# A change to a kernel

A Trainium2 kernel in raw Bass. Each change is traced through the code before it is run; then its result is given, and at the end why.

## The inputs

From the reference program:

~~~python
D_MODEL = 2048
BATCH = 1
SEQ = 512
DEPTH = 1
MEM_LEN = 256
EPS = 1e-6
HG_HEADS = 6
HG_DK = 128
HG_DV = 128
HG_WIDTH = HG_HEADS * HG_DK
HG_CHUNK = 64
DIL_GROUPS = ((128, 1), (512, 4), (2048, 16))
DIL_HEADS_PER_GROUP = 4
DIL_HEADS = DIL_HEADS_PER_GROUP * len(DIL_GROUPS)
DIL_HEAD_DIM = 64
DIL_WIDTH = DIL_HEADS * DIL_HEAD_DIM
DIL_QBLOCK = 128
ALIBI_MAX = 8.0
MEM_HEADS = 4
MEM_HEAD_DIM = 128
MEM_WIDTH = MEM_HEADS * MEM_HEAD_DIM
N_BRANCH = 3
MIX_WIDTH = HG_WIDTH + DIL_WIDTH + MEM_WIDTH
N_IN = 5 * HG_WIDTH + 3 * DIL_WIDTH + MEM_WIDTH + N_BRANCH * D_MODEL
PEER_HEADS = 8
PEER_NKEYS = 128
PEER_N_EXPERTS = PEER_NKEYS * PEER_NKEYS
PEER_HALF = 128
PEER_QDIM = 2 * PEER_HALF
PEER_TOPK = 16
PEER_TBLOCK = 64
kernel_name = "hybrid_hgrn2_dilated_mem_peer_encoder"
_drawn_inputs = setup_inputs
def setup_inputs(seed: int = 0) -> dict:
    key = jax.random.key(seed)
    ks = jax.random.split(key, 20)
    f32 = jnp.float32
    def nrm(k, shape, scale):
        return jax.random.normal(k, shape, f32) * scale
    D = D_MODEL
    return {
        "x": nrm(ks[0], (BATCH, SEQ, D), 1.0),
        "mem": nrm(ks[1], (BATCH, MEM_LEN, D), 1.0),
        "g_mix": 1.0 + nrm(ks[2], (DEPTH, D), 0.02),
        "w_in": nrm(ks[3], (DEPTH, D, N_IN), D ** -0.5),
        "b_gate": nrm(ks[4], (DEPTH, N_BRANCH * D), 0.02),
        "lb_fwd_logits": nrm(ks[5], (DEPTH + 1, HG_WIDTH), 0.1),
        "lb_bwd_logits": nrm(ks[6], (DEPTH + 1, HG_WIDTH), 0.1),
        "g_hgrn": 1.0 + nrm(ks[7], (DEPTH, HG_DV), 0.02),
        "w_mem_kv": nrm(ks[8], (DEPTH, D, 2 * MEM_WIDTH), D ** -0.5),
        "g_mem": 1.0 + nrm(ks[9], (DEPTH, D), 0.02),
        "w_up": nrm(ks[10], (DEPTH, MIX_WIDTH, D), MIX_WIDTH ** -0.5),
        "w_out": nrm(ks[11], (DEPTH, D, D), D ** -0.5),
        "g_ffn": 1.0 + nrm(ks[12], (DEPTH, D), 0.02),
        "w_peer_q": nrm(ks[13], (DEPTH, D, PEER_HEADS * PEER_QDIM), D ** -0.5),
        "peer_sub_keys": nrm(ks[14], (DEPTH, 2, PEER_NKEYS, PEER_HALF), PEER_HALF ** -0.5),
        "peer_u": nrm(ks[15], (DEPTH, PEER_N_EXPERTS, D), D ** -0.5),
        "peer_v": nrm(ks[16], (DEPTH, PEER_N_EXPERTS, D), 0.5),
        "g_final": 1.0 + nrm(ks[17], (D,), 0.02),
    }
def setup_inputs(seed=0):
    import zlib
    import numpy as np
    out = dict(_drawn_inputs(seed))
    spreads = {}
    factors = {'b_gate': 5.08, 'g_hgrn': 14.327, 'g_mem': 7.655, 'g_final': 7.988, 'g_ffn': 3.147}
    for name, (base, spread) in spreads.items():
        noise = np.random.default_rng([zlib.crc32(name.encode()), seed]).standard_normal(out[name].shape)
        drawn = base * np.exp(spread * noise) if base else spread * noise
        out[name] = __import__('jax').numpy.asarray(drawn.astype(out[name].dtype))
    for name, factor in factors.items():
        out[name] = (out[name] * factor).astype(out[name].dtype)
    return out
~~~

## The kernel

This version passes the check below. Parts that the changes do not touch are left out, as marked.

~~~python
from contextlib import ExitStack
import concourse.bass as bass
from concourse import mybir
ALU = mybir.AluOpType
ACT = mybir.ActivationFunctionType
F32 = mybir.dt.float32
F32R = mybir.dt.float32r
U32 = mybir.dt.uint32
I32 = mybir.dt.int32
AX_X = mybir.AxisListType.X
P = 128
D = 2048
KT = D // P
T = 512
# ... lines 15 to 24 left out
NK = 128
LEVELS = [64, 32, 16, 8, 4, 2, 1]
HT = 8
HW = HT * P
DMW = T + 3 * P
# ... lines 30 to 45 left out
C_OUT = C_UP + KT
C_PQ = C_OUT + KT
C_U = C_PQ + 2 * PH
C_V = C_U + NK
# ... lines 50 to 58 stand in the diff
PAIRS_FROM = U_1 + U_2 + 2
PAIRS = (NK - PAIRS_FROM) // 2
SEVEN = ["11", "s2", "12", "s3", "s1", "22", "s4"]
TH = T // 2
# ... lines 63 to 66 left out
C_ID, C_ONE, C_DM = 0, P, 2 * P
# ... lines 68 to 78 left out
class Steps:
    def __init__(self, sem, names, base=0):
        self.sem, self.names, self.n = sem, list(names), len(names)
        self.where = {s: k + 1 for k, s in enumerate(self.names)}
# ... lines 83 to 88 left out
    def at(self, name, it=0):
        return it * self.n + (self.base + self.where[name])
    def wait(self, eng, name, it=0):
        eng.wait_ge(self.sem, self.at(name, it))
# ... lines 93 to 103 left out
def mem_names():
    u = [(h, tt) for h in range(MH) for tt in range(TT)]
    pe = [f"vt{h}" for h in range(MH)] + [f"sc{h}{tt}" for h, tt in u[:2]]
    for k, (h, tt) in enumerate(u):
# ... lines 108 to 114 left out
    for k, (h, tt) in enumerate(u):
        dve += steps(("rc", "sp"), k + 1) + [f"ev{h}{tt}"] + ([f"ov{h - 1}"] if h and tt == 0 else [])
        dve += steps(("mx", "nm"), k + 2)
    return pe, dve + [f"ov{MH - 1}"], [f"ex{h}{tt}" for h, tt in u]
# ... lines 119 to 128 stand in the diff
    return [e for what, e in GATHERS.get(q - ROW_LAG, []) if what == "row"]
T_READY = [8, 10, 12]
SCATTERS = [(tt, TOPK * h + k) for h in range(PH) for tt in range(TG) for k in range(TOPK)]
def key_tiles(g, tt):
# ... lines 133 to 153 left out
def hg_names():
    dve = ["par", "f0", "f1", "k0", "k1", "ks", "vn", "sc0", "sc1", "t00", "t01", "a0"]
# ... lines 156 to 176 left out
def encoder_block_kernel(nc, x_t, mem_t, const, level_mask, params, sub_keys_t,
                         w_kv, w_in, w_up, w_out, w_pq, w_u, w_v, out_t):
    ctx = ExitStack()
    with ctx:
        def sb(name, shape, dt=F32):
            return ctx.enter_context(nc.sbuf_tensor(name, shape, dt))
        def sem(name):
            return ctx.enter_context(nc.semaphore(name))
        def dram(name, shape):
            return nc.dram_tensor(name, shape, F32, kind="Internal").ap()
        gate_dram = dram("gate_scratch", [N_GATE, P, T])
        mix_dram = dram("mix_scratch", [KT, P, T])
        res_dram = dram("residual_scratch", [KT, P, T])
# ... lines 190 to 195 stand in the diff
        xhi = sb("x_hi", [P, KT, T], F32R)
        xlo = sb("x_lo", [P, KT, T], F32R)
        early_a = sb("early_mix_or_gates", [P, 2, T])
        early_b = sb("early_mix_or_one_hots", [P, 6, T])
        def early(k):
            return early_a[:, k] if k < 2 else early_b[:, k - 2]
        cst = sb("constants", [P, NCONST])
        lmask = sb("level_masks", [P, 7, P], I32)
        prm = sb("parameters", [P, NPRM])
        lbt = sb("lower_bounds", [P, HG, 4])
        small = sb("small", [P, 160])
# ... lines 207 to 209 left out
        ident = cst[:, C_ID:C_ID + P]
# ... lines 211 to 215 left out
        psum = ctx.enter_context(nc.psum_tensor("banks", [P, 8, T], F32))
        bank = [psum[:, b] for b in range(8)]
        y_sparse = psum[:, 4:8].rearrange("p a b -> p (a b)")
# ... lines 219 to 254 left out
        gates_added = [sem(f"gates_added{t}") for t in range(TG)]
        gelu_out = [sem(f"gelu_out{b}") for b in range(2)]
        residual_in = sem("residual_in")
        gates_read = [sem(f"gate_matrix_in{b}") for b in range(2)]
        gelu_in = [sem(f"gelu_in{b}") for b in range(4)]
        hid_product = sem("hid_product")
        hid_hi = sem("hid_hi")
        hid_lo = sem("hid_lo")
        y_added = sem("y_added")
        result_out = sem("result_out")
        v_moved = [sem(f"v_moved{b}") for b in range(4)]
        sparse_index = sem("sparse_index")
# ... lines 267 to 272 stand in the diff
        t_hi = sem("quarter_sum_hi")
        t_lo = sem("quarter_sum_lo")
        pair_sum = sem("pair_weight_sum")
        pair_hi = sem("pair_hi")
# ... lines 277 to 304 left out
        def square_slot(r, k, width):
            if k < KT - 1 and r < 2:
                return bank[2 + k % 4][:, 0:width]
            return nsq[:, k % 2, 0:width]
# ... lines 309 to 394 left out
        sel = a(3, TT, P)
# ... lines 396 to 398 left out
        tab = cst[:, C_DM:C_DM + 3 * DMW]
        i16 = tab[:, 0:128].bitcast(U32).rearrange("p (a b c) -> p a b c", a=TT, b=2)
        i16f = tab[:, 128:256].rearrange("p (a b c) -> p a b c", a=TT, b=2)
        best = tab[:, 256:320].rearrange("p (a b) -> p a b", a=TT)
        pos = tab[:, 320:384].bitcast(U32).rearrange("p (a b) -> p a b", a=TT)
        phi = tab[:, 384:448].bitcast(U32).rearrange("p (a b) -> p a b", a=TT)
        plo = tab[:, 448:512].bitcast(U32).rearrange("p (a b) -> p a b", a=TT)
        phif = tab[:, 512:576].rearrange("p (a b) -> p a b", a=TT)
        plof = tab[:, 576:640].rearrange("p (a b) -> p a b", a=TT)
        bsum = tab[:, 768:800]
        brcp = tab[:, 800:832]
        skt = tab[:, 1024:1024 + 2 * NK].rearrange("p (a b) -> p a b", a=2)
        eg = qpt
# ... lines 412 to 414 left out
        for n in ("t2", "t1", "t4"):
            operand_t[n] = [nc.alloc_sbuf_tensor_at(f"{n}_{part}", [P, HT, TH], F32R,
                                                    offset=arena_at + 4 * (a.at + k * HT * TH))
                            for k, part in enumerate(("hi", "lo"))]
            summed_t[n] = [a(HT, TH) for _ in range(2)]
        z75 = carve(a.at + TG * T, 2, TH)
        sums = {n: v.rearrange("p a b -> p (a b)").rearrange("p (k e) -> p k e", e=P) for n, v in
                (("s2", early_a[:]), ("s3", early_b[:, 0:2]), ("s1", early_b[:, 4:6]))}
        sums["s4"] = sums["s2"]
        t3_parts = [tab[:, 0:4 * TH].rearrange("p (k t) -> p k t", k=4),
                    early_b[:, 2:4].rearrange("p a b -> p (a b)").rearrange("p (k t) -> p k t", k=4)]
        z6_c11 = cst[:, C_SCAN:C_SCAN + 2 * TH].rearrange("p (z t) -> p z t", z=2)
        first_product = tab[:, 3 * TD:3 * TD + TH]
        quads = eg.rearrange("p a b -> p (a b)").rearrange("p (h c t) -> p c h t", h=2, c=2)
        a = Area(2 * T)
        yv = a(KT, T)
        rows = a(ROW_BUFS, D)
        htmp = lmask[:].rearrange("p a b -> p (a b)").bitcast(F32)[:, 0:2 * TD].rearrange("p (u t) -> p u t", u=2)
        gsb = early_b[:].rearrange("p a b -> p (a b)").rearrange("p (r j t) -> p r j t", r=2, j=4)
        agb = tab[:, 0:4 * TD].rearrange("p (a b) -> p a b", a=4)
        saved = rows[:, 0]
        per_token = [tab[:, 4 * TD + P * k:4 * TD + P * k + P] for k in range(5)]
# ... lines 437 to 442 stand in the diff
        one_over_d, epsilon = small[:, 74:75], small[:, 75:76]
        dsl = small[:, 8:14]
        dmx, dnm, ddd, ded, dsum = ([small[:, 80 + 32 * u + 4 * k:83 + 32 * u + 4 * k] for u in range(2)]
                                    for k in range(5))
        dzs, dw = (small[:, 16 + 4 * k:19 + 4 * k] for k in range(2))
        dmm, dz, drz = (small[:, 44 + k:45 + k] for k in range(3))
        hpar = small[:, 56:60]
        hdec = small[:, 60:68].rearrange("p (d t) -> p d t", d=2)
        bgc = small[:, 68:74].rearrange("p (u b) -> p u b", u=2)
        lbs = small[:, 80:160]
# ... lines 453 to 456 left out
        def operand_number(i, u, name):
            return 28 * i + (7 * u + SEVEN.index(name) + 1)
        def operand_slot(u, name):
            return (7 * u + SEVEN.index(name)) % 4
# ... lines 461 to 465 left out
        def _(sp):
# ... lines 467 to 475 left out
            row_pieces = v_rows.rearrange("(jb jl i) (kt d) -> jb kt i jl d", jl=HT, i=P, d=P)
# ... lines 477 to 529 left out
            assert m == 2 * C_U and p == 2 * NK
# ... lines 531 to 534 left out
            stream_values(w_v, 2 * C_V)
        @block.gpsimd
        def _(pool):
            def low_halves(first, end):
                with pool.Fori(first // 4, end // 4) as i:
                    for s in range(4):
                        pool.wait_ge(w_hi_made, 4 * i + (s + 1))
                        nc.gpsimd.tensor_tensor(wlo[s][:], raw[s][:], whi[s][:], ALU.subtract).then_inc(w_lo_made, 1)
            def odd_tiles(r, src, his, lows):
                for k in range(1, KT, 2):
                    norm[r][0].wait(pool, f"hi{k}")
                    odd_low[r].done(nc.gpsimd.tensor_tensor(lows[:, k], src[:, k], his[:, k], ALU.subtract), f"lo{k}")
# ... lines 547 to 550 left out
            odd_tiles(2, y, xhi, xlo)
            low_halves(2 * C_PQ + 4, 2 * (C_U + PAIRS_FROM))
            gate_values = gates_dram.rearrange("j i (t o) -> (j i t) o", o=1)
            def add_gate(tt, e):
                if tt == 0 and e == 0:
                    pool.wait_ge(sparse_index, N_INDEX)
                    pool.wait_ge(gates_zeroed, 16 * NK // HT)
                if e % TOPK == 0 and e:
                    pool.wait_ge(gates_added[tt], 16 * e)
                nc.gpsimd.indirect_dma_start(gate_values, bass.IndirectOffsetOnAxis(gate_index[:, tt, e:e + 1], 0),
                                             sel[:, 2, tt, e:e + 1], None, compute_op=ALU.add)\
# ... lines 562 to 586 stand in the diff
                    pool.wait_ge(w_hi_made, m + 1)
# ... lines 588 to 594 stand in the diff
            def round_half(q, s, first=False):
                act.wait_ge(w_loaded[s], 16 * q + 16)
                if not first:
                    act.wait_ge(half_done, 4 * q + (s - 3))
                A.activation(whi[s][:], raw[s][:], ACT.Copy).then_inc(w_hi_made, 1)
# ... lines 600 to 611 left out
            act.dma_start(lmask[:], level_mask).then_inc(masks_in, 16)
            act.sem_inc(acc_free, 2)
            act.sem_inc(acc2_free, 2)
            for s_ in (*gate_out, dil_out, hg_out, *gelu_out):
# ... lines 616 to 620 left out
            def square_tile(r, src, k, width):
# ... lines 622 to 624 left out
                A.activation(square_slot(r, k, width), src[:, k], ACT.Square).then_inc(squared[r], 1)
            def norm_root(r, width):
# ... lines 627 to 653 left out
            for c in range(N_KV):
# ... lines 655 to 658 left out
                A.activation(kvm[:, c], acc[c % 2][:, 0:MEM], ACT.Copy).then_inc(acc_free, 1)
# ... lines 660 to 669 left out
            with act.Fori(0, N_MQ // 2) as i:
                for u in range(2):
                    ahead(C_MQ + u, i, 2, 0)
                    chunk_ready(C_MQ + u, i, 2)
                    A.activation(qm[:, 2 * i + u], acc[u][:], ACT.Copy).then_inc(acc_free, 1)
                    ahead(C_MQ + u, i, 2, 1)
            def gate_chunk_out(n, i, per, b, waited):
                act.wait_ge(gate_out[b], waited + 16)
                A.activation(gst[:, b], acc[n % 2][:], ACT.Copy).then_inc(acc_free, 1)
# ... lines 679 to 746 left out
            act.wait_ge(gates_zeroed, 16 * NK // HT)
            act.dma_start(early_a[:], mix_dram[0:2].rearrange("k p t -> p k t")).then_inc(mix_in[0], 16)
            act.dma_start(early_b[:], mix_dram[2:HT].rearrange("k p t -> p k t")).then_inc(mix_in[0], 16)
            def hg_head(p, v, last=False):
# ... lines 751 to 753 left out
                for c in range(N_HGC - 1):
# ... lines 755 to 758 left out
                    if c == 0:
                        hd.wait_iterations(act, i)
                        A.activation(hq, a_[:], ACT.Copy).then_inc(acc_free, 1)
                    elif c == 1:
                        A.activation(hv, a_[:], ACT.Copy).then_inc(acc_free, 1)
# ... lines 764 to 826 left out
            def mix_high(k):
# ... lines 828 to 831 left out
                A.activation(xhi[:, k], mix_tile(k), ACT.Copy).then_inc(mix_hi, 1)
# ... lines 833 to 862 left out
            for k in range(KT):
# ... lines 864 to 866 left out
                A.activation(xhi[:, k], merged[:, k], ACT.Copy).then_inc(merged_hi, 1)
# ... lines 868 to 895 left out
            def query_chunk(u, i):
                chunk_ready(C_PQ + u, i, 2)
                A.activation(qpt[:, u], acc[u][:], ACT.Copy).then_inc(acc2_free, 1)
# ... lines 899 to 911 left out
            def expert_chunk(c, i, per, beside=None, after=None, staging=eg):
# ... lines 913 to 920 left out
                act.wait_ge(gelu_out[u], i * (8 * per) + 16 * (c // 2) + 16)
# ... lines 922 to 924 left out
                act.dma_start(act_dram[i * per + c], staging[:, u]).then_inc(gelu_out[u], 16)
# ... lines 926 to 930 left out
            expert_chunk(1, 0, 2, staging=early_a)
            expert_chunks(2, U_1 - 2)
            tk.wait_iterations(act, PH)
            A.activation(sel[:, 2], sel[:, 2], ACT.Exp).then_inc(gate_exp, 1)
            expert_chunks(U_1, U_2)
            def operand_hi(i, u, name):
# ... lines 937 to 941 left out
                if isinstance(n, int) and n <= 4:
# ... lines 943 to 945 left out
                A.activation(whi[operand_slot(u, name)][:], operand_source(name), ACT.Copy).then_inc(pair_hi, 1)
            def last_chunk_ahead(c, names, beside=None):
# ... lines 948 to 951 left out
                act.wait_ge(gelu_out[c % 2], 16 * (c // 2) + 16)
                A.activation(eg[:, c % 2], acc[c % 2][:], ACT.Gelu).then_inc(acc2_free, 1)
                operand_hi(0, 0, names[1])
                act.wait_ge(acc2_free, 2 * PH + c + 3)
                act.dma_start(act_dram[c], eg[:, c % 2]).then_inc(gelu_out[c % 2], 16)
            def quarter_sums_hi():
                for k, n in enumerate(("t1", "t2", "t4")):
                    act.wait_ge(t_step, T_READY[k])
                    A.activation(operand_t[n][0][:], summed_t[n][1], ACT.Copy).then_inc(t_hi, 1)
            def third_sum_hi():
                act.wait_ge(half_done, 2 * (C_U + PAIRS_FROM) - 1)
                for k in range(2):
                    A.activation(xhi[:, 4 * k:4 * k + 4, TH:T], t3_parts[k], ACT.Copy).then_inc(t_hi, 1)
            quarter_sums_hi()
# ... lines 966 to 978 stand in the diff
                    load_gelu((k + 4) // 8, (k + 4) % 8)
            def value_hi(s):
                act.wait_ge(w_loaded[s], 16 * (2 * C_V // 4) + 16)
                act.wait_ge(pair_done, 7 * PAIRS - 3 + s)
                A.activation(whi[s][:], raw[s][:], ACT.Copy).then_inc(w_hi_made, 1)
            def load_residual(part):
                act.dma_start(yv[:, HT * part:HT * part + HT], res_dram[HT * part:HT * part + HT].rearrange("k p t -> p k t"))\
                    .then_inc(residual_in, 16)
            def pair(i, u, last=False):
# ... lines 988 to 994 left out
                if last:
                    for t in range(TG):
# ... lines 997 to 1001 left out
                A.activation(first_product, bank[4][:, 0:TH], ACT.Copy).then_inc(pair_copied, 1)
# ... lines 1003 to 1010 left out
                act.wait_ge(gelu_out[0], 64 * i + 16 * (PAIRS_FROM // 2 + u) + 16)
                gelu(quads[:, 0, 0], z6_c11[:, 1])
                if last:
# ... lines 1014 to 1016 left out
                    for k in range(2):
                        act.wait_ge(hid_product, k + 1)
# ... lines 1019 to 1039 left out
                gelu(eg.rearrange("p a b -> p (a b)")[:, TH:3 * TH], eg.rearrange("p a b -> p (a b)")[:, TH:3 * TH])
                act.wait_ge(pair_gelu, 12 * i + (3 * (u + 1) + 3))
                for b in range(2):
                    act.dma_start(act_dram[8 * i + (PAIRS_FROM + 2 * u + b)].rearrange("p (h t) -> p h t", h=2), quads[:, b])                        .then_inc(gelu_out[b], 16)
# ... lines 1044 to 1055 left out
            for b in range(2):
                act.wait_ge(gelu_out[b], 16 * (NK // 2) + 16)
            def sub_block(s, par, prepare, more):
                for x in range(KT):
                    if prepare and x in PREPARED_AT:
                        k = PREPARED_AT.index(x)
                        hidden(s + 1, k, 1 - par)
                        if k < 4:
                            load_gelu(s + 1, k + 4)
                        elif more:
                            load_gelu(s + 2, k - 4)
                        if more and k % 4 == 3:
                            load_gates(s + 2, k // 4)
# ... lines 1069 to 1075 stand in the diff
                            round_half((2 * C_V + KT * s + x + 4) // 4, (x + 4) % 4)
                        act.wait_ge(y_added, KT * s + x + 1)
                        square_tile(3, yv, x, T)
                    elif isinstance(s, int):
                        m = 2 * C_V + KT * s + x + 4
                        round_half(m // 4, m % 4)
                    else:
                        round_half((s - par) * 4 + m // 4, m % 4)
            with act.Fori(0, 7) as i:
                for par in range(2):
                    sub_block(2 * i + par, par, True, True)
# ... lines 1087 to 1090 left out
            for k in range(0, KT, 2):
                norm[3][1].wait(act, f"xn{k + 1}")
                act.dma_start(out_t[k:k + 2].rearrange("k p t -> p k t"), yv[:, k:k + 2]).then_inc(result_out, 16)
            act.wait_ge(result_out, 16 * (KT // 2))
        @block.vector
        def _(dve):
# ... lines 1097 to 1106 left out
            def sum_tile(r, k, width):
                dve.wait_ge(squared[r], k + 1)
                if k == 0:
                    V.tensor_copy(nrm[:, 0:width], square_slot(r, 0, width)).then_inc(summed[r], 1)
# ... lines 1111 to 1310 left out
            def hg_head(pair, v, last=False):
                i = 2 * pair + v
                hd.done(V.tensor_copy(hpar, lbt[:, i]), "par")
                for d in range(2):
                    dve.wait_ge(acc_free, pair * (2 * N_H) + (C_H + N_H * v + 2 + d + 3))
                    hd.wait(dve, "par", i)
# ... lines 1317 to 1349 left out
                for l in range(7):
# ... lines 1351 to 1356 left out
                    def half(ap, odd):
                        return ap.rearrange("p (m c) -> p m c", c=2 * L)[:, :, L * odd:L * odd + L]
# ... lines 1359 to 1412 left out
            def mix_low(k):
                dve.wait_ge(mix_hi, k + 1)
                V.tensor_tensor(xlo[:, k], mix_tile(k), xhi[:, k], ALU.subtract).then_inc(mix_lo, 1)
# ... lines 1416 to 1424 left out
            def merged_low(k):
                dve.wait_ge(merged_hi, k + 1)
                V.tensor_tensor(xlo[:, k], merged[:, k], xhi[:, k], ALU.subtract).then_inc(merged_lo, 1)
# ... lines 1428 to 1457 left out
            def residual_tile(u, i, last=False):
# ... lines 1459 to 1461 left out
                V.tensor_tensor(y[:, 2 * i + u], xres[:, u], acc[u][:], ALU.add).then_inc(out_read, 1)
                if not last:
                    dve.wait_ge(squared[2], 2 * i + (u + 1))
                    dve.wait_ge(summed[2], 2 * i + (u + 1))
                    V.tensor_tensor(nrm, nrm, square_slot(2, u, T), ALU.add).then_inc(summed[2], 1)
# ... lines 1467 to 1474 left out
            with dve.Fori(0, PH) as i:
# ... lines 1476 to 1513 left out
                tk.done(V.tensor_tensor(sel[:, 2, :, bass.ds(TOPK * i, TOPK)], best,
                                        best[:, :, 0:1].broadcast_to([P, TT, TOPK]), ALU.subtract), "sub")
# ... lines 1516 to 1521 left out
                for p, f in ((0, phif), (1, plof)):
# ... lines 1523 to 1530 left out
                    tk.done(V.reduce_sum(sel[:, p, :, bass.ds(TOPK * i, TOPK)], eq2, AX_X), f"out{p}")
            dve.wait_ge(gate_exp, 1)
            e = sel[:, 2].rearrange("p a (h k) -> p (a h) k", k=TOPK)
            V.reduce_sum(bsum, e, AX_X).then_inc(gate_soft, 1)
# ... lines 1535 to 1540 left out
                dve.wait_ge(sparse_index, n)
            index_step(1, V.tensor_tensor(hid_sparse, ident, iota, ALU.mult))
            index_step(2, V.reduce_sum(small[:, 79:80], hid_sparse, AX_X))
            for t in range(TG):
# ... lines 1545 to 1554 stand in the diff
            index_step(13, V.tensor_copy(v_index, hid_sparse))
            index_step(14, V.tensor_scalar(act_sparse, hid_sparse, float(T), small[:, 78:79], ALU.mult, ALU.add))
            index_step(15, V.tensor_copy(act_index, act_sparse))
            index_step(16, V.tensor_copy(gate_sparse, sel[:, 2, TT - 1]))
# ... lines 1559 to 1565 left out
            (h11, h12, h21, h22), (l11, l12, l21, l22) = ([quarter(v, a_, b) for a_ in range(2) for b in range(2)]
                                                          for v in (xhi, xlo))
            other = summed_t["t4"][0]
            quarter_step(V.tensor_tensor(other, l22, l12, ALU.subtract))
            for k, part in enumerate(t3_parts):
                four = slice(4 * k, 4 * k + 4)
                quarter_step(V.tensor_tensor(part, h22[:, four], h12[:, four], ALU.subtract))
                quarter_step(V.tensor_tensor(part, part, other[:, four], ALU.add))
            t1, t2, t4 = (summed_t[n][1] for n in ("t1", "t2", "t4"))
            quarter_step(V.tensor_tensor(other, l12, l11, ALU.subtract))
            quarter_step(V.tensor_tensor(t1, h12, h11, ALU.subtract))
            quarter_step(V.tensor_tensor(t1, t1, other, ALU.add))
            assert step[0] == T_READY[0]
            quarter_step(V.tensor_tensor(t2, h22, t1, ALU.subtract))
            quarter_step(V.tensor_tensor(t2, t2, l22, ALU.add))
            assert step[0] == T_READY[1]
            quarter_step(V.tensor_tensor(t4, h21, t2, ALU.subtract))
            quarter_step(V.tensor_tensor(t4, t4, l21, ALU.add))
            assert step[0] == T_READY[2]
            for k, n in enumerate(("t1", "t2", "t4")):
                dve.wait_ge(t_hi, k + 1)
                V.tensor_tensor(operand_t[n][1][:], summed_t[n][1], operand_t[n][0][:], ALU.subtract).then_inc(t_lo, 1)
            def third_sum_low():
                for k in range(2):
                    dve.wait_ge(t_hi, 4 + k)
                    V.tensor_tensor(xlo[:, 4 * k:4 * k + 4, TH:T], t3_parts[k], xhi[:, 4 * k:4 * k + 4, TH:T],
                                    ALU.subtract).then_inc(t_lo, 1)
# ... lines 1593 to 1610 left out
            def operand_lo(i, u, name):
                dve.wait_ge(pair_hi, operand_number(i, u, name))
                s = operand_slot(u, name)
                V.tensor_tensor(wlo[s][:], operand_source(name), whi[s][:], ALU.subtract).then_inc(pair_lo, 1)
# ... lines 1615 to 1622 left out
            def pair(i, u, last=False, between=lambda k: None):
# ... lines 1624 to 1627 left out
                def stored(b):
                    dve.wait_ge(gelu_out[b], 64 * i + 16 * (PAIRS_FROM // 2 + u) + 16)
                def add(out, x, banks):
                    V.tensor_tensor(out, x, banks, ALU.add).then_inc(pair_out, 1)
# ... lines 1632 to 1640 left out
                add(z6_c11, first_product.unsqueeze(1).broadcast_to([P, 2, TH]), both(5))
# ... lines 1642 to 1651 left out
                add(z75, z6_c11[:, 0:1].broadcast_to([P, 2, TH]), both(6))
                stored(1)
                result(2)
                add(quads[:, 1, 1], z75[:, 0], bank[6][:, TH:T])
# ... lines 1656 to 1662 left out
                    between(2)
                done(7)
                stored(0)
                add(eg.rearrange("p a b -> p (a b)")[:, TH:3 * TH].rearrange("p (z t) -> p z t", z=2), z75, both(7))
# ... lines 1667 to 1680 stand in the diff
                    product(0, 0)
                    product(0, 1)
                for k in ((), (0, 1), (2, 3, 4, 5))[part]:
                    low_part(0, k, 0)
                    product(0, k + 2)
            with dve.Fori(0, PAIRS // 4 - 1) as i:
                for u in range(4):
                    pair(i, u)
            for u in range(4):
# ... lines 1690 to 1709 stand in the diff
                    if s == 0 and x % HT == 0:
                        dve.wait_ge(residual_in, 16 * (x // HT) + 16)
                    if s < 15 and x in PREPARED_AT:
                        product(s + 1, PREPARED_AT.index(x))
                    dve.wait_ge(half_done, 2 * C_V + q + 1)
                    if s:
                        dve.wait_ge(y_added, q + 1 - KT)
                    if s == 15 and x == 0:
                        dve.wait_ge(sparse_turned, 1)
                        for k in range(KT):
                            ins = V.tensor_tensor(yv[:, k, TD:T], yv[:, k, TD:T],
# ... lines 1721 to 1727 stand in the diff
                        add_row(e)
                    if s == 15 and x < KT - 1:
                        sum_tile(3, x, T)
            norm_rest(3, yv, T, P_FIN)
        @block.tensor
        def _(pe):
            M = nc.tensor
            def pe_loop(first, end):
                return nc.Fori(first, end, engines=bass.OrderedEngineSet([mybir.EngineType.PE]), hint_back_edge=True)
            def half(m, s, out, tiles, k0, first, last, his=xhi, los=xlo, ready=None, width=T):
                pe.wait_ge(w_lo_made, m + 1)
                for k in tiles:
                    if ready is not None:
                        ready(k0 + k)
                    h, l = (v[:, k0 + k] if width == T else v[:, k0 + k, 0:width] for v in (his, los))
                    f, e = first and k == tiles[0], last and k == tiles[-1]
                    M.matmul(out, whi[s][:, k], h, start=f, stop=False)
                    M.matmul(out, whi[s][:, k], l, start=False, stop=False)
                    ins = M.matmul(out, wlo[s][:, k], h, start=False, stop=e)
                return ins
            def chunk_half(n, i, per, x, width=T, halves=1, **operands):
                s = (2 * n + x) % 4
                ins = half(i * (2 * per) + (2 * n + x), s, acc[n % 2][:, 0:width], list(range(8)), 8 * x, x == 0,
# ... lines 1751 to 1760 left out
            def mean_of_squares(r, width, sums):
                last = square_slot(r, KT - 1, width)
# ... lines 1763 to 2034 left out
            def product_of(i, u, name, out, k0, b0, his=xhi, los=xlo):
# ... lines 2036 to 2038 left out
                for k in range(HT):
                    h, l = his[:, k0 + k, cols], los[:, k0 + k, cols]
                    M.matmul(out, whi[s][:, k], h, start=k == 0, stop=False)
                    M.matmul(out, whi[s][:, k], l, start=False, stop=False)
                    ins = M.matmul(out, wlo[s][:, k], h, start=False, stop=k == HT - 1)
# ... lines 2044 to 2067 left out
            def sub_block_products(s, par):
                first = isinstance(s, int) and s == 0
                for x in range(KT):
                    if not (first and x < 4):
                        pe.wait_ge(y_added, KT * s + (x - 3))
                    if not first and x == 0:
                        pe.wait_ge(hid_lo, 8 * s + 8)
                    if isinstance(s, int) and s == 15 and x == 2:
                        pe.wait_ge(sparse_saved, 4)
# ... lines 2077 to 2084 stand in the diff
            sub_block_products(1, 1)
            with pe_loop(1, 7) as i:
                for par in range(2):
                    sub_block_products(2 * i + par, par)
# ... lines 2089 to 2092 left out
def _constants():
# ... lines 2094 to 2098 left out
    for g, dil in enumerate(DILATIONS):
# ... lines 2100 to 2110 left out
    for l, L in enumerate(LEVELS):
# ... lines 2112 to 2114 left out
def kernel(**inputs):
# ... lines 2116 to 2122 left out
    def rows(v):
# ... lines 2124 to 2165 left out
~~~

## The check

Each version is built for the chip and then run in the instruction-level simulator with its race detector on. The run must end, and the outputs must be finite and agree with the reference within bounds. A version can fail by a data race, a semaphore race, a deadlock, NaN or inf, wrong values, a read of memory that it has not written, or a refusal by the build. The simulator fills memory that was never written with NaN and refuses most reads of bytes that still belong to an earlier tile.

## Change 1, to the kernel above

~~~diff
--- before.py
+++ after.py
@@ -50,9 +50,13 @@
 HALVES = 2 * (C_V + NK)
 U_1, U_2 = 14, 8
 TD = T - P
+EXTRA = 16
+TV = TD - EXTRA
+E_GROUPS = P // EXTRA
+E_SLOTS = P // E_GROUPS
 TG = TD // P
 NE = NK * NK
-HID_BLOCK = 32
+HID_BLOCK = 16
 ROW_BUFS = 3
 ROW_LAG = 3
 N_INDEX = 16
@@ -119,10 +123,12 @@
 PREPARED_AT = [0, 2, 4, 6, 8, 10, 12, 13]
 def gathers_at():
     at = {}
+    for j in range(E_SLOTS):
+        at.setdefault((2 * j) // 3, []).append(("extra_act", j))
     for e in range(P):
-        at.setdefault(1 + e if e < HID_BLOCK else 33 + (3 * (e - HID_BLOCK)) // 2, []).append(("act", e))
-    for e in range(P):
-        at.setdefault(36 + (3 * e) // 2, []).append(("row", e))
+        at.setdefault(12 + (4 * e) // 3, []).append(("act", e))
+    for n in range(E_SLOTS + P):
+        at.setdefault(13 + (3 * n) // 2, []).append(("row", n))
     return at
 GATHERS = gathers_at()
 def rows_added_at(q):
@@ -190,6 +196,7 @@
         act_dram = dram("gelu_scratch", [NK, P, T])
         gates_dram = dram("gate_matrix_scratch", [NK, P, TD])
         v_rows = dram("expert_rows_scratch", [NE, D])
+        extra_dram = dram("extra_tokens_scratch", [3, EXTRA, P])
         raw = [sb(f"w_raw{s}", [P, HT, P]) for s in range(4)]
         whi = [sb(f"w_hi{s}", [P, HT, P], F32R) for s in range(4)]
         wlo = [sb(f"w_lo{s}", [P, HT, P], F32R) for s in range(4)]
@@ -267,6 +274,12 @@
         act_in = [sem(f"act_in{b}") for b in range(P // HID_BLOCK)]
         rows_in = [sem(f"rows_in{b}") for b in range(ROW_BUFS)]
         rows_added = sem("rows_added")
+        extra_out = sem("extra_tokens_out")
+        extra_in = sem("extra_tokens_in")
+        extra_act_in = sem("extra_act_in")
+        extra_hid = sem("extra_hid")
+        extra_saved = sem("extra_sums_saved")
+        extra_turned = sem("extra_sums_turned")
         sparse_saved = sem("sparse_saved")
         sparse_turned = sem("sparse_turned")
         t_step = sem("quarter_sum_step")
@@ -437,6 +450,13 @@
         v_index, act_index = (per_token[k].bitcast(U32) for k in range(2))
         gate_sparse, act_sparse, hid_sparse = per_token[2:5]
         gate_index = tab[:, 4 * TD + 5 * P:4 * TD + (5 + TG) * P].bitcast(U32).rearrange("p (a b) -> p a b", a=TG)
+        per_extra = tab[:, 4 * TD + (5 + TG) * P:4 * TD + (5 + TG) * P + 6 * EXTRA]\
+            .rearrange("p (k j) -> p k j", j=EXTRA)
+        extra_index, extra_act_index = (per_extra[:, k].bitcast(U32) for k in range(2))
+        extra_gate, extra_act, extra_hidden, group_ones = (per_extra[:, k] for k in range(2, 6))
+        extra_numbers = lmask[:].rearrange("p a b -> p (a b)")[:, 0:2 * P].bitcast(U32).rearrange("p (a b) -> p a b", a=2)
+        extra_sums = [early_a[:].rearrange("p a b -> p (a b)"), eg.rearrange("p a b -> p (a b)")]
+        extra_turns = [bank[2 + h][:, TD:T].rearrange("p (k t) -> p k t", t=EXTRA) for h in range(2)]
         gate_place = sw.rearrange("p a b c -> p (a b c)")[:, 0:TG * P].rearrange("p (a b) -> p a b", a=TG)
         mxs = small[:, 0:8]
         rms = [small[:, 24 + TT * r:24 + TT * r + TT] for r in range(4)]
@@ -562,25 +582,39 @@
                     .then_inc(gates_added[tt], 16)
             for tt, e in SCATTERS:
                 add_gate(tt, e)
+            last_tokens = slice(P - EXTRA, P)
+            for k, v in enumerate((extra_numbers[last_tokens, 0], extra_numbers[last_tokens, 1])):
+                pool.dma_start(extra_dram[k].bitcast(U32), v).then_inc(extra_out, 16)
+            pool.dma_start(extra_dram[2], sel[last_tokens, 2, TG - 1]).then_inc(extra_out, 16)
+            pool.wait_ge(extra_out, 48)
+            by_group = extra_dram.rearrange("k t (g j) -> (t g) k j", j=E_SLOTS)
+            pool.dma_start(per_extra[:, 0:3], by_group).then_inc(extra_in, 16)
             low_halves(2 * C_V, 2 * C_V + 4)
             act_values = act_dram.rearrange("j i (t o) -> (j i t) o", o=1)
+            def gather_extra_act(j):
+                if j == 0:
+                    pool.wait_ge(extra_in, 16)
+                    for b in range(2):
+                        pool.wait_ge(gelu_out[b], 16 * (NK // 2) + 16)
+                nc.gpsimd.indirect_dma_start(extra_act[:, j:j + 1], None, act_values,
+                                             bass.IndirectOffsetOnAxis(extra_act_index[:, j:j + 1], 0))\
+                    .then_inc(extra_act_in, 16)
             def gather_act(e):
                 if e == 0:
                     pool.wait_ge(sparse_index, N_INDEX)
-                    for b in range(2):
-                        pool.wait_ge(gelu_out[b], 16 * (NK // 2) + 16)
                 nc.gpsimd.indirect_dma_start(act_sparse[:, e:e + 1], None, act_values,
                                              bass.IndirectOffsetOnAxis(act_index[:, e:e + 1], 0))\
                     .then_inc(act_in[e // HID_BLOCK], 16)
-            def gather_row(e):
-                if e == 0:
+            def gather_row(n):
+                if n == 0:
                     for b in range(4):
                         pool.wait_ge(v_moved[b], 16 * (2 * NK // 4))
-                if e >= ROW_BUFS:
-                    pool.wait_ge(rows_added, e - ROW_BUFS + 1)
-                nc.gpsimd.indirect_dma_start(rows[:, e % ROW_BUFS], None, v_rows,
-                                             bass.IndirectOffsetOnAxis(v_index[:, e:e + 1], 0))\
-                    .then_inc(rows_in[e % ROW_BUFS], 16)
+                if n >= ROW_BUFS:
+                    pool.wait_ge(rows_added, n - ROW_BUFS + 1)
+                e = n - E_SLOTS
+                index = extra_index[:, n:n + 1] if e < 0 else v_index[:, e:e + 1]
+                nc.gpsimd.indirect_dma_start(rows[:, n % ROW_BUFS], None, v_rows, bass.IndirectOffsetOnAxis(index, 0))\
+                    .then_inc(rows_in[n % ROW_BUFS], 16)
             for q in range(2 * NK):
                 m = 2 * C_V + 4 + q
                 if m < HALVES:
@@ -588,7 +622,7 @@
                     nc.gpsimd.tensor_tensor(wlo[m % 4][:], raw[m % 4][:], whi[m % 4][:], ALU.subtract)\
                         .then_inc(w_lo_made, 1)
                 for what, e in GATHERS.get(q, []):
-                    (gather_act if what == "act" else gather_row)(e)
+                    {"act": gather_act, "extra_act": gather_extra_act, "row": gather_row}[what](e)
         @block.scalar
         def _(act):
             A = nc.scalar
@@ -966,13 +1000,13 @@
             last_chunk_ahead(PAIRS_FROM - 2, ("11", "s2"))
             last_chunk_ahead(PAIRS_FROM - 1, ("12", "s3"), third_sum_hi)
             def load_gates(s, r):
-                act.dma_start(gsb[:, r], gates_dram[bass.ds(8 * s + 4 * r, 4)].rearrange("j p t -> p j t"))\
+                act.dma_start(gsb[:, r, :, 0:TV], gates_dram[bass.ds(8 * s + 4 * r, 4)][:, :, 0:TV].rearrange("j p t -> p j t"))\
                     .then_inc(gates_read[r], 16)
             def load_gelu(s, k):
-                act.dma_start(agb[:, k % 4], act_dram[8 * s + k, :, 0:TD]).then_inc(gelu_in[k % 4], 16)
+                act.dma_start(agb[:, k % 4, 0:TV], act_dram[8 * s + k, :, 0:TV]).then_inc(gelu_in[k % 4], 16)
             def hidden(s, k, half):
                 act.wait_ge(hid_product, 8 * s + (k + 1))
-                A.activation(xhi[:, 8 * half + k, 0:TD], htmp[:, k % 2], ACT.Copy).then_inc(hid_hi, 1)
+                A.activation(xhi[:, 8 * half + k, 0:TV], htmp[:, k % 2, 0:TV], ACT.Copy).then_inc(hid_hi, 1)
             def hidden_first(k):
                 hidden(0, k, 0)
                 if k >= 2:
@@ -1069,7 +1103,7 @@
                     m = 2 * C_V + KT * par + x + 4
                     if isinstance(s, int) and s == 15:
                         if x == 0:
-                            act.wait_ge(rows_added, P)
+                            act.wait_ge(rows_added, E_SLOTS + P)
                             for c in range(4):
                                 A.activation(saved[:, T * c:T * c + T], bank[4 + c], ACT.Copy).then_inc(sparse_saved, 1)
                         if x < KT - 4:
@@ -1545,10 +1579,14 @@
                 index_step(3 + t, V.tensor_scalar(small[:, 68 + t:69 + t], small[:, 79:80], float(P * t), None, ALU.add))
             index_step(6, V.scalar_tensor_tensor(gate_place, sel[:, 1, 0:TG], float(P), sel[:, 0, 0:TG],
                                                  ALU.mult, ALU.add))
+            V.tensor_copy(extra_numbers[:, 0], gate_place[:, TG - 1])
+            V.tensor_scalar(extra_numbers[:, 1], gate_place[:, TG - 1], float(T), small[:, 68 + TG - 1:69 + TG - 1],
+                            ALU.mult, ALU.add)
             for t in range(TG):
                 index_step(7 + t, V.tensor_scalar(gate_place[:, t], gate_place[:, t], float(TD), small[:, 68 + t:69 + t],
                                                   ALU.mult, ALU.add))
             index_step(10, V.tensor_copy(gate_index, gate_place))
+            V.reduce_sum(group_ones, ident.rearrange("p (t g) -> p t g", g=E_GROUPS), AX_X)
             index_step(11, V.tensor_scalar(small[:, 78:79], small[:, 79:80], float(TD), None, ALU.add))
             index_step(12, V.scalar_tensor_tensor(hid_sparse, sel[:, 1, TT - 1], float(P), sel[:, 0, TT - 1],
                                                   ALU.mult, ALU.add))
@@ -1667,14 +1705,16 @@
                 if not last:
                     operand_lo(*following, "s3")
             def product(s, k):
+                if isinstance(s, int) and s == 0 and k == 0:
+                    dve.wait_ge(extra_out, 48)
                 dve.wait_ge(gates_read[k // 4], 16 * s + 16)
                 dve.wait_ge(gelu_in[k % 4], 32 * s + 16 * (k // 4 + 1))
                 if not (isinstance(s, int) and s == 0 and k < 2):
                     dve.wait_ge(hid_lo, 8 * s + (k - 1))
-                V.tensor_tensor(htmp[:, k % 2], agb[:, k % 4], gsb[:, k // 4, k % 4], ALU.mult).then_inc(hid_product, 1)
+                V.tensor_tensor(htmp[:, k % 2, 0:TV], agb[:, k % 4, 0:TV], gsb[:, k // 4, k % 4, 0:TV], ALU.mult).then_inc(hid_product, 1)
             def low_part(s, k, half):
                 dve.wait_ge(hid_hi, 8 * s + (k + 1))
-                V.tensor_tensor(xlo[:, 8 * half + k, 0:TD], htmp[:, k % 2], xhi[:, 8 * half + k, 0:TD], ALU.subtract)\
+                V.tensor_tensor(xlo[:, 8 * half + k, 0:TV], htmp[:, k % 2, 0:TV], xhi[:, 8 * half + k, 0:TV], ALU.subtract)\
                     .then_inc(hid_lo, 1)
             def first_hidden(part):
                 if part == 0:
@@ -1690,20 +1730,31 @@
                 pair(PAIRS // 4 - 1, u, u == 3, first_hidden)
             for k in range(6, 8):
                 low_part(0, k, 0)
-            def add_row(e):
-                dve.wait_ge(rows_in[e % ROW_BUFS], 16 * (e // ROW_BUFS) + 16)
-                if e % HID_BLOCK == 0:
+            def add_row(n):
+                dve.wait_ge(rows_in[n % ROW_BUFS], 16 * (n // ROW_BUFS) + 16)
+                e = n - E_SLOTS
+                if n == 0:
+                    dve.wait_ge(extra_act_in, 16 * E_SLOTS)
+                    V.tensor_tensor(extra_hidden, extra_act, extra_gate, ALU.mult).then_inc(extra_hid, 1)
+                    dve.wait_ge(extra_hid, 1)
+                if n == E_SLOTS:
+                    dve.wait_ge(rows_added, n)
+                    for h in range(2):
+                        V.tensor_copy(extra_sums[h], y_sparse[:, h * HW:h * HW + HW]).then_inc(extra_saved, 1)
+                    dve.wait_ge(extra_saved, 2)
+                if e >= 0 and e % HID_BLOCK == 0:
                     block = slice(e, e + HID_BLOCK)
                     dve.wait_ge(act_in[e // HID_BLOCK], 16 * HID_BLOCK)
                     V.tensor_tensor(hid_sparse[:, block], act_sparse[:, block], gate_sparse[:, block], ALU.mult)\
                         .then_inc(sparse_index, 1)
                     dve.wait_ge(sparse_index, N_INDEX + 1 + e // HID_BLOCK)
-                if e == 0:
-                    V.tensor_scalar(y_sparse, rows[:, 0], hid_sparse[:, 0:1], None, ALU.mult).then_inc(rows_added, 1)
+                hid = extra_hidden[:, n:n + 1] if e < 0 else hid_sparse[:, e:e + 1]
+                if n == 0 or e == 0:
+                    V.tensor_scalar(y_sparse, rows[:, n % ROW_BUFS], hid, None, ALU.mult).then_inc(rows_added, 1)
                 else:
-                    dve.wait_ge(rows_added, e)
-                    V.scalar_tensor_tensor(y_sparse, rows[:, e % ROW_BUFS], hid_sparse[:, e:e + 1], y_sparse,
-                                           ALU.mult, ALU.add).then_inc(rows_added, 1)
+                    dve.wait_ge(rows_added, n)
+                    V.scalar_tensor_tensor(y_sparse, rows[:, n % ROW_BUFS], hid, y_sparse, ALU.mult, ALU.add)\
+                        .then_inc(rows_added, 1)
             for s in range(16):
                 for x in range(KT):
                     q = KT * s + x
@@ -1721,7 +1772,11 @@
                                                   y_sparse[:, P * k:P * k + P], ALU.add)
                         ins.then_inc(sparse_saved, 1)
                         dve.wait_ge(sparse_saved, 5)
-                    V.tensor_tensor(yv[:, x, 0:TD], yv[:, x, 0:TD], bank[x % 4][:, 0:TD], ALU.add).then_inc(y_added, 1)
+                    if s == 14 and x in (2, 3):
+                        dve.wait_ge(extra_turned, x - 1)
+                        extra = yv[:, HT * (x - 2):HT * (x - 2) + HT, TV:TD]
+                        V.tensor_tensor(extra, extra, extra_turns[x - 2], ALU.add)
+                    V.tensor_tensor(yv[:, x, 0:TV], yv[:, x, 0:TV], bank[x % 4][:, 0:TV], ALU.add).then_inc(y_added, 1)
                     if s < 15 and x - 1 in PREPARED_AT:
                         low_part(s + 1, PREPARED_AT.index(x - 1), (s + 1) % 2)
                     for e in rows_added_at(q):
@@ -2077,8 +2132,14 @@
                         for k in range(KT):
                             ins = M.transpose(y_sparse[:, P * k:P * k + P], saved[:, P * k:P * k + P], ident)
                         ins.then_inc(sparse_turned, 1)
+                    if isinstance(s, int) and s == 14 and x in (2, 3):
+                        pe.wait_ge(extra_saved, 2)
+                        for k in range(HT):
+                            ins = M.matmul(extra_turns[x - 2][:, k], extra_sums[x - 2][:, P * k:P * k + P], group_ones,
+                                           start=True, stop=True)
+                        ins.then_inc(extra_turned, 1)
                     m = KT * s + (2 * C_V + x)
-                    half(m, (2 * C_V + x) % 4, bank[x % 4][:, 0:TD], list(range(8)), 8 * par, True, True, width=TD,
+                    half(m, (2 * C_V + x) % 4, bank[x % 4][:, 0:TV], list(range(8)), 8 * par, True, True, width=TV,
                          ready=(lambda k: pe.wait_ge(hid_lo, k + 1)) if first and x == 0 else None)\
                         .then_inc(half_done, 1)
             sub_block_products(0, 0)
~~~

### Trace

1. The hunks in order.
 - Constants: EXTRA=16, TV=384-16=368, E_GROUPS=8, E_SLOTS=16, HID_BLOCK 32→16.
 - `gathers_at`: a new kind "extra_act"; "row" now numbers 0..143.
 - DRAM `extra_dram` [3,16,128]; six new semaphores, and `act_in` grows from 4 to 8.
 - Views: `per_extra` in `tab`, `extra_numbers` on `lmask`, `extra_sums` on `early_a`/`eg`, `extra_turns` in banks 2 and 3.
 - Pool: three stores, one reload, new gathers.
 - ACT: loads and rounding cut to TV; wait `E_SLOTS + P`.
 - DVE index code: `extra_numbers`, `group_ones`.
 - DVE products and low parts cut to TV, with an `extra_out` wait.
 - `add_row` rewritten; DVE adds turned sums at s=14.
 - PE: matmuls at s=14; halves at width TV.

2. Space in `tab`. It has 3*DMW = 3*896 = 2688 columns. `per_extra` starts at 4*384+8*128 = 2560 and needs 96, so it ends at 2656. It lies past `agb` (0:1536), `first_product` (1152:1408) and `gate_index` (2176:2560). It fits with 32 columns over.

3. Who fills `extra_numbers`? Step 6 puts 128*sel1+sel0 in `gate_place`. Then `V.tensor_copy(extra_numbers[:, 0], gate_place[:, TG - 1])` converts it, and column 1 becomes number*512 + small[:,70]; column 70 was set by step 5 to p+256, the token number in tile 2. The maximum is 16383*512+383 < 2^23, exact in fp32. The in-place rewrite of `gate_place[:,2]` is step 9, behind VectorE's own waits on `sparse_index` 7 and 8, whose increments come from VectorE instructions after both reads. These writes carry no increment, but later VectorE instructions reach `sparse_index` 16, on which the pool waits. Closed.

4. Is the reload's layout right? `"k t (g j) -> (t g) k j"` with j=16, g=8 makes 16*8=128 partitions at a uniform step of 16 elements, matching `per_extra[:, 0:3]` of [128,3,16]. Partition 8t+g holds slots 16g..16g+15 of token 368+t. The rows stored are partitions 112..127 of tile 2, tokens 368..383. `group_ones` sums `ident` over g: entry (p,t) is 1 when p//8 = t. Consistent.

5. DRAM ordering. Three stores each add 16 to `extra_out`; the pool waits 48, the full total, before reloading. The DMA page says only the full count shows the data landed, and 48 is that. `extra_in` 16 is awaited before the first indexed gather, and row gathers follow on the same pool queue.

6. Can `htmp` overwrite `extra_numbers` before it is stored? `htmp[:, 0]` covers `lmask` columns 0:384 and `extra_numbers` 0:256. The first product has s=0, k=0 and now waits `extra_out` 48. That closes it. Pool reaches those stores after the scatters, which do not wait on products, so the wait forms no cycle.

7. Could `sel` be overwritten while its store runs? `sel` is in the arena, and so is `yv`. The residual load is issued on ACT. No printed line of `pair(..., last)` orders it against the new store; the visible ACT wait `hid_product` there would imply `extra_out`, but its position is not shown. Whether `yv` and `sel` share bytes is set in left-out lines, so this remains an open doubt.

8. Gather schedule.
 - extra_act j at 2j//3: 0 and 1 at q=0, 15 at q=10.
 - act 0 at 12, act 127 at 181. Rows: n=0 at 13, 16 at 37, 143 at 227. VectorE adds three later: 16, 40, 230.
 - VectorE q=16 needs `extra_act_in` 256, complete after pool q=10.
 - Block b needs acts up to q≈32+21b, used at 40+24b: b=0 32 before 40, b=7 181 before 208.
 - Row n waits `rows_added` n-2; n=3 at q=17 needs row 0, added at 16.
 - The pool at q needs half q, which needs `y_added` only to q-3. No cycle.
 - `gather_act(0)` lost its `gelu_out` waits, but extra gather 0 on the same queue has them.

9. `add_row` counts. n=0 starts `y_sparse` with `tensor_scalar`; n=16 waits `rows_added` 16, copies both halves, waits `extra_saved` 2, then restarts with slot 0. `rows_in[n%3]` waits 16*(n//3)+16 with one gather in flight per buffer. `act_in` waits 16*16 per block. ACT waits 144 at s=15, and the last add comes at q=230, before 240. Right.

10. Are `early_a` and `eg` free at q=40? Their last readers include DMAs to `act_dram`. The pool waited both `gelu_out` totals before the extra gathers, and VectorE waited on those gathers. Ordered.

11. Banks 2 and 3 at s=14. `extra_turns[h]` uses columns 384:512, eight slices of 16. At x=2 PE has waited `y_added` 16*14-1=223, so the prior read of bank 2 (q=222) is finished. The same holds for bank 3 at x=3. Then the half writes columns 0:368 with start=True. Does that destroy the sums? The PSUM page says only the bits are cleared in the bank and data not written stays readable. VectorE waits `half_done` and `extra_turned`, reads, then increments `y_added`; PE returns to bank 2 at x=6 only after 14*16+3. No collision.

12. The matmul operands: stationary [128 slots,128 features], moving [128,16], fp32 in SBUF, output [128,16] in one bank. The result is feature by token, added to `yv[:, 8h:8h+8, 368:384]`. Halves add only 0:368 and s=15 covers 384:512, so every token is served once. The later squares at s=15 wait on later `y_added`.

13. Is s=14 an integer on PE? The loop is `pe_loop(1, 7)`, s=2..13, so 14 comes after, in left-out lines; `s == 15` already relies on that form. VectorE runs a Python range. The widths agree at TV in the loads, product, hidden, low part and half; nothing reads 368:384 of `xhi` afterwards in the printed code.

14. Weighing: semaphore values, banks and indices close. The riskiest new access is the `lmask` overlay, closed by `dve.wait_ge(extra_out, 48)`; the `sel` store against the residual load is unproven either way. The forecast is a pass, with a data race as the chief alternative.

Verdict before the run: it passes the check (chance of passing: 71 in 100).

### Result

The version passed the check. It also gave the right result on a Trainium2 chip.

## Why change 1 passed

A near version failed with a data race:

~~~text
RaceCondition: Single-core race (core 0)
WRITE(level_masks) without proper synchronization with prior op READ(level_masks) that updates extra_tokens_out to 16, but this WRITE only waited on extra_tokens_out >= 0. The prior op is SDMA packets on SWDGE queue 0 (qPoolDynamic) engines 0,1,2,3,4,5,6,7,8,9,10,11,12,13,14,15 (#384 on engine 0).
Prior Instruction I-2653 :  PL DMACopy out=[dt.uint32@extra_tokens_scratch_set:[[128, 16], [1, 128]]] in=[dt.uint32@level_masks_set+100352:[[896, 16], [1, 128]]] queue=qPoolDynamic mode=Copy oob_is_err=True cce_op=AluOpType.bypass single_packet=False ant_dge_precooked=False  update:S[extra_tokens_out]+=16
[cut]
~~~

From that version to this one (the hunks that bear on the fault; 2 others are left out):

~~~diff
--- before.py
+++ after.py
@@ -1706,4 +1706,6 @@
                     operand_lo(*following, "s3")
             def product(s, k):
+                if isinstance(s, int) and s == 0 and k == 0:
+                    dve.wait_ge(extra_out, 48)
                 dve.wait_ge(gates_read[k // 4], 16 * s + 16)
                 dve.wait_ge(gelu_in[k % 4], 32 * s + 16 * (k // 4 + 1))
~~~

The place where it could most easily have broken is the reuse of `lmask`. `extra_numbers` takes columns 0:256 of `lmask`, and `htmp[:, 0]` takes columns 0:384 of the same bytes, of which the first product writes 0:368. The pool's two stores of `extra_numbers` read them by DMA, while VectorE's first `product` writes them.

`dve.wait_ge(extra_out, 48)` at s=0, k=0 orders the two. The three stores give 16 each, so 48 means all have finished reading.

The near version lacked that wait. Its message names the store I-2653, which reads `level_masks_set+100352`. That is partition 112 (112*896 = 100352), column 0, with 128 columns: `extra_numbers[last_tokens, 0]`. It says the later WRITE "only waited on extra_tokens_out >= 0". The writer's line is cut; it is likely the `htmp` write of the first product.

The wait makes no cycle in the printed lines: before the stores the pool waits on `norm` steps, `w_hi_made`, `sparse_index`, `gates_zeroed` and `gates_added`, none of which a product raises.

The rule is the message's: a compute write over bytes that a DMA reads needs proper synchronization with that DMA, such as a wait on the semaphore that DMA raises or, as in step 10, on something issued behind such a wait. The Trainium skill's DMA page adds that only the full increment shows the transfer finished. Later products follow on the same VectorE queue.

The trace in hindsight. The forecast was right. Step 6 decided it: it put `htmp[:, 0]` over `extra_numbers` and closed the overlap with the wait on 48, which is what the near version's run shows. The "128 slots" of step 12 are 128 rows of one token and one group each, as step 4 has it. Recounted: 2656 of 2688 columns, rows 0, 16 and 143 at 13, 37 and 227 at the pool, adds at 16, 40 and 230, `y_added` 223 and 224 before banks 2 and 3.

Step 7 left the `sel` store against the residual load open, on left-out lines; the two share no bytes, and `rows[:, 2]`, which does reuse those of `sel`, is gathered behind the pool's own wait on `extra_out` 48. Step 13 took the s=14 call from left-out lines, and right values bear it out. Step 10 weighed only the DMA readers of `early_a` and `eg`, not the operand reads of the sums that `early_a` also holds.

To carry over. When a change parks data for a DMA store in bytes that a later compute instruction overwrites, look for a wait by that later engine, before the first overwrite, on the store's own semaphore at its full count or, as in step 10, on something issued behind such a wait.
